# A change to a kernel

A Trainium2 kernel in Tile. Each change is traced through the code before it is run; then its result is given, and at the end why.

## The reference

~~~python
import numpy as np
def setup_inputs():
    batch, heads, seq, dim = 8, 12, 512, 64
    return {
        "Q": np.random.randn(batch, heads, seq, dim).astype(np.float32),
        "K": np.random.randn(batch, heads, seq, dim).astype(np.float32),
        "V": np.random.randn(batch, heads, seq, dim).astype(np.float32),
    }
def reference(Q: np.ndarray, K: np.ndarray, V: np.ndarray) -> np.ndarray:
    Q_feat = np.maximum(0, Q)
    K_feat = np.maximum(0, K)
    KV = np.einsum('bhkd,bhkv->bhdv', K_feat, V)
    K_sum = np.sum(K_feat, axis=2)
    numerator = np.einsum('bhqd,bhdv->bhqv', Q_feat, KV)
    denominator = np.einsum('bhqd,bhd->bhq', Q_feat, K_sum)
    return (numerator / (denominator[:, :, :, None] + 1e-10)).astype(np.float32)
import numpy as _np_drawn
_drawn = setup_inputs
def setup_inputs():
    _np_drawn.random.seed(103631162)
    return _drawn()
~~~

## The kernel

This version passes the check below.

~~~python
from concourse import mybir
import concourse.bass as bass
import concourse.tile as tile
def kernel_body(
    tc: tile.TileContext,
    Q: bass.AP,
    K: bass.AP,
    V: bass.AP,
    out: bass.AP,
):
    nc = tc.nc
    B, H, S, D = Q.shape
    assert D == 64
    P = 128
    D1, D4 = D + 1, D + 4
    R = S * 4 // P
    RQ = 2 * R
    U = RQ // 2
    NO = B * H // 8
    assert NO * 8 == B * H and R == 16
    RING = 6
    NOUT = 11
    RUNS = (1,) * 11
    HEAD = 5
    fp32 = mybir.dt.float32
    bf16 = mybir.dt.bfloat16
    Act = mybir.ActivationFunctionType
    Alu = mybir.AluOpType
    PE, PL, VE, AC, SP = nc.tensor, nc.gpsimd, nc.vector, nc.scalar, nc.sync
    def view(X):
        return X.rearrange("b h s d -> (b h s d)").rearrange("(n p f) -> n p f", p=P, f=RQ * D)
    Qr, Kr, Vr, Or = view(Q), view(K), view(V), view(out)
    def sb(name, shape, dt):
        return nc.alloc_sbuf_tensor(name, shape, dt)[:]
    handles = []
    def sems(*names):
        new = [nc.alloc_semaphore(n) for n in names]
        handles.extend(new)
        return new
    ident = sb("ident", [P, P], bf16)
    ident32 = sb("ident32", [P, P], fp32)
    mask_k = sb("mask_k", [P, 2], fp32)
    mask_v = sb("mask_v", [P, 2], fp32)
    mask_h = sb("mask_h", [P, 8, 2], fp32)
    k_all = sb("k_all", [P, RING, RQ, D], bf16)
    v_all = sb("v_all", [P, RING, RQ, D], bf16)
    q_all = sb("q_all", [P, RING + 1, U * P], bf16)
    o_sb = [sb(f"o_sb{i}", [P, RQ, D], fp32) for i in range(NOUT)]
    k8, v8 = o_sb[0], o_sb[1]
    q_sb = sb("q_sb", [P, U, P], bf16)
    qt_sb = sb("qt_sb", [P, U, P], bf16)
    kf = [sb(f"kf{i}", [P, R, 2, D], bf16) for i in range(2)]
    vo_all = sb("vo", [P, 2, R, 2, D4], bf16)
    vo = [vo_all[:, i] for i in range(2)]
    kvd = sb("kvd", [P, 8, 2 * D1], bf16)
    ot = sb("ot", [P, U, 8, 16], fp32)
    own = sb("own", [P, U, 8, 2], fp32)
    den = sb("den", [P, RQ], fp32)
    rec = [sb(f"rec{i}", [P, RQ], fp32) for i in range(2)]
    ps_kv = nc.alloc_psum_tensor("ps_kv", [P, 2, 512], fp32)[:]
    ps_q = [nc.alloc_psum_tensor(f"ps_q{i}", [P, 512], fp32)[:] for i in range(2)]
    ps_o = [nc.alloc_psum_tensor(f"ps_o{i}", [P, 1024], fp32)[:] for i in range(2)]
    ps_den = ps_q[1][:, 0:256].rearrange("p (u h c) -> p u h c", u=U, h=8)
    ID, STG, PR0, PR1, DEN, NRM0, NRM1, DV = sems(
        "id", "stg", "pr0", "pr1", "den", "nrm0", "nrm1", "dv")
    VC, KVD, OT = sems("vc", "kvd", "ot")
    CQ0, CQ1, CK0, CK1, CB0, CB1, CD, CO0, CO1 = sems(
        "cq0", "cq1", "ck0", "ck1", "cb0", "cb1", "cd", "co0", "co1")
    landed = {}
    ALL, LAST = sems("all", "last")
    stored = [sems(f"st{o}")[0] if o + NOUT < NO else ALL if o < NO - 2 else LAST for o in range(NO)]
    def land(name):
        landed[name], = sems(name)
        return landed[name]
    PE.addr_align(256, offset=0, max_nops=0)
    with tc.tile_critical(no_gpsimd_drain=True):
        SP.dma_start(out=k8.rearrange("p r d -> p (r d)"), in_=Kr[0]).then_inc(land("k0"), 16)
        AC.dma_start(out=v8.rearrange("p r d -> p (r d)"), in_=Vr[0]).then_inc(land("v0"), 16)
    tc.close()
    tc.compile()
    PL.dma_start(out=q_all[:, RING], in_=Qr[0], single_packet=True).then_inc(land("q0"), 16)
    run_of = {0: 0}
    def slot(o):
        return (o - 1) % RING if o > 0 else RING
    def load(o, n):
        last, to = o + n - 1 - RING, slot(o)
        for X, tile_, c, freed in ((Kr, k_all, "k", PR1), (Vr, v_all, "v", VC), (Qr, q_all, "q", None)):
            if last > 0 and freed:
                PL.wait_ge(freed, last + 1)
            t = tile_ if c == "q" else tile_.rearrange("p n r d -> p n (r d)")
            PL.dma_start(out=t[:, to:to + n], in_=X[o:o + n].rearrange("n p f -> p n f"),
                         single_packet=True).then_inc(land(f"{c}{o}"), 16)
        for i in range(o, o + n):
            run_of[i] = o
    def store(eng, o):
        eng.wait_ge(NRM1, o + 2)
        kw = {"single_packet": True} if eng is PL else {}
        eng.dma_start(out=Or[o], in_=o_sb[(o + 2) % NOUT].rearrange("p r d -> p (r d)"), **kw).then_inc(stored[o], 16)
    PL.memset(ident, 0.0).then_inc(ID, 1)
    PL.wait_ge(ID, 1)
    PL.affine_select(out=ident, in_=ident, compare_op=Alu.not_equal, fill=1.0, base=0,
                     pattern=[[-1, P]], channel_multiplier=1).then_inc(ID, 1)
    o, done = 1, 0
    for n in RUNS:
        while done < o + n - 1 - RING - HEAD + 1:
            store(PL, done)
            done += 1
        load(o, n)
        o += n
    assert o == NO
    for i in range(done, NO - 2):
        store(PL, i)
    for i in range(NO - 2, NO):
        store(SP, i)
    seen = set()
    def arrived(eng, c, o):
        s = landed[f"{c}{run_of[o]}"]
        if (eng.engine, s.num) not in seen:
            seen.add((eng.engine, s.num))
            eng.wait_ge(s, 16)
    def back(j):
        for v in range(8):
            t = PE.transpose(ps_o[j][:, P * v:P * v + P], ot[:, 8 * j + v].rearrange("p h c -> p (h c)"), ident32)
        t.then_inc((CB0, CB1)[j], 1)
    def turn(i):
        PE.wait_ge(STG, i)
        for j in range(2):
            if j:
                PE.wait_ge(DEN, i)
            dst = ps_q[j].bitcast(bf16).rearrange("p (u f) -> p u f", u=U // 2)
            for u in range(U // 2):
                t = PE.transpose(dst[:, u], q_sb[:, j * (U // 2) + u], ident)
            t.then_inc((CQ0, CQ1)[j], 1)
        for g in range(2):
            if g == 0:
                PE.wait_ge(VC, i)
            PE.wait_ge((PR0, PR1)[g], i)
            for r in range(R):
                for half in range(2):
                    rows = slice(64 * half, 64 * half + 64)
                    t = PE.matmul(ps_kv[:, half, 0:2 * (D + 2)].rearrange("p (t d) -> p t d", t=2),
                                  kf[g][rows, r].rearrange("p s d -> p (s d)"), vo[g][rows, r, :, 1:D4 - 1],
                                  start=(g == 0 and r == 0), stop=(g == 1 and r == R - 1), skip_group_check=True)
            t.then_inc((CK0, CK1)[g], 1)
        PE.wait_ge(OT, i)
        back(0)
        back(1)
        PE.wait_ge(KVD, i)
        for u in range(U):
            t = PE.matmul(ps_den[:, u], qt_sb[:, u], kvd[:, :, 0:2 * D1:2 * D1 - 1],
                          start=True, stop=True, skip_group_check=True)
        t.then_inc(CD, 1)
        q = qt_sb.rearrange("p u (h c) -> p u h c", h=8)
        for j in range(2):
            PE.wait_ge((NRM0, NRM1)[j], i)
            ps = ps_o[j].rearrange("p (h u c) -> p h u c", h=4, u=U)
            for h in range(4):
                t = PE.matmul(ps[:, h], kvd[:, 4 * j + h, 1:2 * D + 1], q[:, :, 4 * j + h, :],
                              start=True, stop=True, skip_group_check=True)
            t.then_inc((CO0, CO1)[j], 1)
    with PE.Fori(1, NO + 2) as i:
        turn(i)
    def v_rows(o, g):
        rows = slice(R * g, R * g + R)
        return v_all[:, slot(o), rows] if o > 0 else v8[:, rows]
    def k_rows(o, g):
        rows = slice(R * g, R * g + R)
        return k_all[:, slot(o), rows] if o > 0 else k8[:, rows]
    def v_scalar(o):
        arrived(AC, "v", o)
        if o == 0:
            AC.wait_ge(ID, 5)
        AC.activation(vo[0][:, :, 1, 2:D + 2], v_rows(o, 0), Act.Copy, scale=mask_v[:, 1:2]).then_inc(VC, 1)
    v_scalar(0)
    for o in range(NO):
        for j in range(2):
            AC.wait_ge((CQ0, CQ1)[j], o + 1)
            AC.activation(qt_sb[:, j * (U // 2):(j + 1) * (U // 2)],
                          ps_q[j].bitcast(bf16).rearrange("p (u f) -> p u f", u=U // 2), Act.Relu)
        AC.wait_ge(CK1, o + 1)
        for s in range(2):
            for c in range(2):
                t = AC.copy(
                    kvd[64 * c:64 * c + 64, s::2, c * D1:c * D1 + D1].rearrange("p (g t) d -> p g t d", t=2),
                    ps_kv[64 * s:64 * s + 64, :, 0:2 * (D + 2)].rearrange(
                        "p g (t d) -> p g t d", t=2)[:, :, :, c:c + D1])
        t.then_inc(KVD, 1)
        if o + 1 < NO:
            v_scalar(o + 1)
        for j in range(2):
            AC.wait_ge((CO0, CO1)[j], o + 1)
            t = AC.copy(ot[:, :, 4 * j:4 * j + 4],
                        ps_o[j].rearrange("p (h u c) -> p u h c", h=4, u=U))
        t.then_inc(OT, 1)
    AC.wait_ge(KVD, NO)
    AC.wait_ge(VC, NO)
    AC.sem_inc(KVD, 1)
    AC.sem_inc(VC, 1)
    def prep(o, g):
        arrived(VE, "k", o)
        for s in range(2):
            VE.tensor_scalar(kf[g][:, :, s, :], k_rows(o, g), scalar1=0.0,
                             scalar2=mask_k[:, s:s + 1], op0=Alu.max, op1=Alu.mult)
        arrived(VE, "v", o)
        for t in range(1 + g):
            if t and o:
                VE.wait_ge(DV, 2 * o + DV0)
            x = VE.tensor_scalar(vo[g][:, :, t, 2:D + 2], v_rows(o, g), scalar1=mask_v[:, t:t + 1],
                                 scalar2=None, op0=Alu.mult)
        x.then_inc((PR0, PR1)[g], 1)
    def stage(o):
        arrived(VE, "q", o)
        VE.tensor_copy(q_sb.rearrange("p u f -> p (u f)"), q_all[:, slot(o)]).then_inc(STG, 1)
    def norm(o):
        dst = o_sb[(o + 2) % NOUT]
        if o >= NOUT:
            VE.wait_ge(stored[o - NOUT], 16)
        if o == NO - 1:
            VE.wait_ge(DV, 2 * o + 2 + DV0)
        if o == NOUT - 1:
            VE.wait_ge(VC, 1)
        for j in range(2):
            rs = slice(R * j, R * j + R)
            VE.wait_ge((CB0, CB1)[j], o + 2)
            VE.tensor_tensor(dst[:, rs], ps_o[j].rearrange("p (r d) -> p r d", d=D),
                             rec[o % 2][:, rs].unsqueeze(2).to_broadcast([P, R, D]),
                             op=Alu.mult).then_inc((NRM0, NRM1)[j], 1)
    def denominators(o):
        VE.wait_ge(CD, o + 1)
        VE.scalar_tensor_tensor(
            own.rearrange("p u h c -> p u (h c)"), ps_den.rearrange("p u h c -> p u (h c)"), 1e-10,
            mask_h.rearrange("p h c -> p (h c)").unsqueeze(1).to_broadcast([P, U, 16]),
            op0=Alu.add, op1=Alu.mult).then_inc(DEN, 1)
        VE.wait_ge(DEN, o + 2)
        VE.tensor_reduce(out=den.rearrange("p (u c) -> p u c", c=2), in_=own.rearrange("p u h c -> p u c h"),
                         op=Alu.add, axis=mybir.AxisListType.X).then_inc(DV, 1)
        VE.wait_ge(DV, 2 * o + 1 + DV0)
        VE.reciprocal(rec[o % 2], den).then_inc(DV, 1)
    VE.memset(kvd.rearrange("p h d -> p (h d)").bitcast(fp32), 0.0).then_inc(DEN, 1)
    VE.memset(ot.rearrange("p u h c -> p (u h c)"), 0.0).then_inc(OT, 1)
    VE.wait_ge(ID, 2)
    VE.tensor_copy(ident32, ident).then_inc(ID, 1)
    VE.wait_ge(ID, 3)
    VE.tensor_reduce(out=mask_v, in_=ident32.rearrange("p (a t b) -> p t a b", a=2, t=2),
                     op=Alu.add, axis=mybir.AxisListType.XY).then_inc(ID, 1)
    VE.tensor_reduce(out=mask_k, in_=ident32.rearrange("p (t s b) -> p s t b", t=4, s=2),
                     op=Alu.add, axis=mybir.AxisListType.XY).then_inc(NRM0, 1)
    VE.tensor_reduce(out=mask_h, in_=ident32.rearrange("p (h b) -> p h b", h=8).unsqueeze(2).to_broadcast([P, 8, 2, 16]),
                     op=Alu.add, axis=mybir.AxisListType.X).then_inc(NRM1, 1)
    VE.wait_ge(ID, 4)
    VE.tensor_copy(vo_all.rearrange("p g r t d -> p (g r) t d")[:, :, :, 1:D4 - 1][:, :, :, 0:D + 2:D1],
                   mask_v.unsqueeze(1).unsqueeze(3).to_broadcast([P, 2 * R, 2, 2])).then_inc(ID, 1)
    DV0 = 0
    VE.wait_ge(ID, 5)
    prep(0, 0)
    prep(0, 1)
    stage(0)
    for o in range(NO):
        if o + 1 < NO:
            VE.wait_ge(CK0, o + 1)
            prep(o + 1, 0)
            stage(o + 1)
        if o > 0:
            norm(o - 1)
        denominators(o)
        if o + 1 < NO:
            prep(o + 1, 1)
    for s in (STG, PR0, PR1):
        VE.wait_ge(s, NO)
        VE.sem_inc(s, 1)
    norm(NO - 1)
    SP.wait_ge(CO1, NO + 1)
    SP.wait_ge(ALL, 16 * (NOUT - 2))
    SP.wait_ge(LAST, 32)
    used = sorted(s.num for s in handles)
    assert used == list(range(used[0], used[-1] + 1))
    SP.sem_clear(range(used[0], used[-1] + 1))
_INS = ['Q', 'K', 'V']
_OUTS = [((8, 12, 512, 64), 'float32')]
def kernel(**inputs):
    import numpy as _np
    import concourse.bacc as _bacc
    import concourse.tile as _tile
    from concourse import mybir as _mybir
    from concourse.bass_utils import run_bass_kernel_spmd as _run
    nc = _bacc.Bacc("TRN2", target_bir_lowering=False, num_devices=1)
    arrays, args = {}, []
    for name in _INS:
        a = _np.ascontiguousarray(inputs[name])
        if a.dtype.kind in "iu":
            a = a.astype(_np.int64)
        arrays[f"in_{name}_dram"] = a
        args.append(nc.dram_tensor(f"in_{name}_dram", a.shape, _mybir.dt.from_np(a.dtype), kind="ExternalInput").ap())
    for i, (shape, dtype) in enumerate(_OUTS):
        dt = _mybir.dt.from_np(_np.dtype(dtype))
        args.append(nc.dram_tensor(f"out_{i}_dram", shape, dt, kind="ExternalOutput").ap())
    with _tile.TileContext(nc) as tc:
        kernel_body(tc, *args)
    r = _run(nc, [arrays], core_ids=[0])
    got = tuple(r.results[0][f"out_{i}_dram"] for i in range(len(_OUTS)))
    return got[0]
~~~

## The check

Each version is built for the chip and then run in the instruction-level simulator with its race detector on. The run must end, and the outputs must be finite and agree with the reference within bounds. A version can fail by a data race, a semaphore race, a deadlock, NaN or inf, wrong values, a read of memory that it has not written, or a refusal by the build. The simulator fills memory that was never written with NaN and refuses most reads of bytes that still belong to an earlier tile. Tile gives a tile its slot at its first write; tiles of one tag take their slots in the order in which the code first writes them, while other ready work may be reordered; a deadlock over slots is found when the kernel is built. The race detector takes semaphore waits and drains, with what follows from them, as order. Queue order serves between TensorE's matmuls and transposes, except in the row-tile case below; on another engine it does not order a compute instruction's write after an earlier compute instruction's read, whatever the distance. It also counts as data races, when nothing orders them, two engines on one PSUM bank and 32-partition quadrant, reads included; two matmuls from different row tiles of one tiling mode into one bank and quadrant; and two Pool instructions in which different Q7 cores both read or both write the same 16 partitions, the cores being counted from each operand's start partition. A wait on an engine's compute instruction covers its earlier compute instructions. Most reads of SBUF or PSUM bytes last written under another tensor's name are refused, padding included.

## Change 1, to the kernel above

~~~diff
--- before.py
+++ after.py
@@ -122,7 +122,7 @@
         for v in range(8):
             t = PE.transpose(ps_o[j][:, P * v:P * v + P], ot[:, 8 * j + v].rearrange("p h c -> p (h c)"), ident32)
         t.then_inc((CB0, CB1)[j], 1)
-    def turn(i):
+    def into(i):
         PE.wait_ge(STG, i)
         for j in range(2):
             if j:
@@ -142,6 +142,9 @@
                                   kf[g][rows, r].rearrange("p s d -> p (s d)"), vo[g][rows, r, :, 1:D4 - 1],
                                   start=(g == 0 and r == 0), stop=(g == 1 and r == R - 1), skip_group_check=True)
             t.then_inc((CK0, CK1)[g], 1)
+    def turn(i):
+        with PE.If(i < NO + 1):
+            into(i)
         PE.wait_ge(OT, i)
         back(0)
         back(1)
~~~

### Trace

1. Hunk 1 renames the first half of `turn` to `into(i)`. That half holds the STG, DEN, VC and PR0/PR1 waits, the transposes into `ps_q`, the matmuls into `ps_kv`, and the CQ0/CQ1 and CK0/CK1 increments. Hunk 2 adds a new `turn` that calls `into(i)` only under `PE.If(i < NO + 1)`. `back`, the `ps_den` matmuls and the `ps_o` matmuls stay unconditional.

2. Trip counts: B*H = 96, so NO = 12, and `PE.Fori(1, NO + 2)` gives i = 1..13. Trips 1..12 satisfy i < 13 and keep the old instruction order; only trip 13 skips `into`. Operand legality does not change, since no operand is new. The printed code uses `PE.Fori` but never `PE.If`; whether the builder accepts that form is not shown, and nothing printed speaks against it.

3. Does anyone need the increments lost in trip 13? CQ0, CQ1, CK0 and CK1 now end at 12. ScalarE waits `(CQ0, CQ1)[j], o + 1` and `CK1, o + 1`, at most 12 at o = 11. VectorE waits `CK0, o + 1` only while o + 1 < 12, so at most 11. No waiter is starved.

4. Can trip 13 finish? OT gets 1 from the memset plus 12 from ScalarE, 13 in all. KVD gets 12 plus `AC.sem_inc(KVD, 1)`, also 13. NRM0 and NRM1 get 1 at setup plus one per norm; norm(11) brings 13 after CB0/CB1 reach 13, which `back` supplies. The chain back, norm(11), CO1 = 13, SP has no cycle.

5. Waits that left trip 13: STG >= 13, DEN >= 13, VC >= 13, PR0 >= 13 and PR1 >= 13. DEN counts 1 from the `kvd` memset, then one per denominators, so denominators(o) brings o + 2; the skipped DEN >= 13 stood for denominators(11). That instruction reads `ps_den`, which is `ps_q[1][:, 0:256]`, on VectorE. Question: does trip 13 still write `ps_den`, and does another wait cover that read?

6. The write remains: after `PE.wait_ge(KVD, i)` the U = 16 matmuls go to `ps_den[:, u]` with i = 13. In a middle trip, i = 6, the DEN >= 6 wait in `into` covers denominators(4), and those matmuls rewrite the area only after it. At i = 12 DEN >= 12 covers denominators(10). At i = 13 the waits ahead of the matmuls are only OT >= 13 and KVD >= 13.

7. Does either one bring VectorE's order along? Both reach 13 by ScalarE increments. ScalarE waits on ID 5 at the start, then only on CQ, CK, CO, KVD and VC; the last two are its own, the others come from TensorE. TensorE's own latest VectorE wait is NRM1 >= 12 in trip 12, which is norm(10). In the VectorE loop at o = 11, `norm(o - 1)` precedes `denominators(o)`, so norm(10) says nothing about denominators(11). The wait for NRM0 >= 13 that would cover it stands after the `ps_den` matmuls.

8. So denominators(11), released by CD >= 12, reads `ps_den` while the trip 13 matmuls write the same bytes, with no semaphore path between them. TensorE must go through the ScalarE copies and `back` first, which likely gives VectorE time, but that is timing. The Trainium skill's PSUM page says TensorE and VectorE on one bank and quadrant at once are a collision, to be guarded by semaphores. The new values equal the old ones (`kvd` and `qt_sb` unchanged), yet the accesses are unordered all the same.

9. Other places: `back` in trip 13 writes `ps_o`, last read by ScalarE (covered by OT 13) and by VectorE in norm(10) (covered by NRM 12). `ps_kv` and `ps_q[0]` get no write in trip 13.

10. At the end, `SP.sem_clear` follows CO1 >= 13. The STG, PR0 and PR1 bumps precede norm(11) on VectorE, and NRM1 reaches TensorE before CO1. VC differs: `AC.sem_inc(VC, 1)` follows the KVD bump on ScalarE, and with VC >= 13 skipped no one waits for it. The clear is therefore unordered with that increment, a second fault, met later than step 8.

11. Weighing: no deadlock and unchanged values in all likelihood. The missing DEN wait leaves the trip 13 `ps_den` write unordered with VectorE's last read on every schedule, and a detector that works from waits should report it before the VC clear is reached. The forecast is a data race on `ps_q1`, with the VC semaphore race as the runner-up.

Verdict before the run: it fails with a data race (chance of passing: 4 in 100).

### Result

The version failed with a data race.

~~~text
PsumBankConflict: PSUM bank conflict (core 0): PE WRITE(ps_q1) and the earlier DVE READ(ps_q1) both use PSUM bank 3, partitions 0-31, and nothing orders them: the earlier instruction is DVE instruction #159 and engine PE is only synchronized with DVE instructions through #158.
Prior Instruction I-778 : DVE TensorScalarPtr wait:S[cd]>=12 out=[dt.float32@own_set:[[256, 128], [1, 256]]] in=[dt.float32@ps_q1_set:[[512, 128], [1, 256]], 0.0000000001, dt.float32@mask_h_set:[[16, 128], [0, 16], [1, 16]]] op0=AluOpType.add reverse0=False op1=AluOpType.mult reverse1=False apply_transpose=False is_tensor_scalar_addr=False is_scalar_tensor_tensor=True is_tensor_tensor_scan=False negate_second_output=False  update:S[den]++1
Current Instruction I-288 :  PE Matmult wait:S[kvd]>=R[PE_PE_tile_linear_relu_attention_kernel_fori_176_i_snap_179] out=[dt.float32@ps_q1_set:[[512, 128], [1, 16]]] in=[dt.bfloat16@kvd_set:[[1040, 128], [130, 8], [129, 2]], dt.bfloat16@qt_sb_set:[[2048, 128], [1, 128]]] start_tensor_calc=True stop_tensor_calc=True tile_size=(128, 128) tile_position=(0, 0) 
~~~

## Trying a fix

Steps 5 to 8 found it: DVE #159 is denominators(11) with CD >= 12, and PE, synchronized through #158, rewrites ps_q1 in trip 13. The `ps_den` matmuls need their own DEN wait. Step 10's unawaited VC bump goes, with the equally unneeded STG, PR0 and PR1 bumps.

~~~diff
--- before.py
+++ after.py
@@ -150,4 +150,5 @@
         back(1)
         PE.wait_ge(KVD, i)
+        PE.wait_ge(DEN, i)
         for u in range(U):
             t = PE.matmul(ps_den[:, u], qt_sb[:, u], kvd[:, :, 0:2 * D1:2 * D1 - 1],
@@ -197,7 +198,5 @@
         t.then_inc(OT, 1)
     AC.wait_ge(KVD, NO)
-    AC.wait_ge(VC, NO)
     AC.sem_inc(KVD, 1)
-    AC.sem_inc(VC, 1)
     def prep(o, g):
         arrived(VE, "k", o)
@@ -269,7 +268,4 @@
         if o + 1 < NO:
             prep(o + 1, 1)
-    for s in (STG, PR0, PR1):
-        VE.wait_ge(s, NO)
-        VE.sem_inc(s, 1)
     norm(NO - 1)
     SP.wait_ge(CO1, NO + 1)
~~~

DEN reaches 13 only with denominators(11), which needs just CD >= 12 from trip 12, so the wait closes the race without a cycle. STG, PR0, PR1 and VC now end at 12, all awaited by TensorE in trip 12, before CO1 reaches 13 and the clear runs. KVD keeps its bump for trip 13. The remaining risk is an ordering that one of the removed waits supplied; OT, DV, NRM0 and NRM1 appear to cover the later accesses. Chance of passing: 88 in 100.

The patched version passed the check.

The run confirms that the patched version builds and passes; it was not run on a chip. The patch cures the fault: `PE.wait_ge(DEN, i)` puts `denominators(11)` before the trip 13 write. In trips 1 to 12 it repeats a wait of `into`, so it adds order only in trip 13, and the skip stays. Neither the removal of the VC bump nor that of the STG, PR0 and PR1 bumps was tested alone.

## Why change 1 failed

The deciding rule is in the check and the Trainium skill's PSUM page: guard by bank and quadrant with semaphores. Before the change, trip 13 still ran `PE.wait_ge(DEN, i)` inside the block, and that protected `ps_den`.

On a chip an overlap would raise the collision error and spoil the read. ScalarE copies and 16 transposes lie between, so whether the two overlap there is not run.

The trace in hindsight. Steps 5 to 8 decided it: the lost DEN >= 13, the `ps_den` write that remains, and norm(10) as the last order all match the message.

Step 7 is false in "then only on CQ, CK, CO, KVD and VC": ScalarE also waits through `arrived(AC, "v", o)`. The last of those loads follows Pool waits that reach at most prep(5, 1), by PR1 >= 6, and norm(0), by NRM1 >= 2, both long before `denominators(11)`, so the finding holds.

Step 2's open doubt about `PE.If` is settled, since the failing version built and its matmul in trip 13 was checked. Step 10's VC fault, `AC.sem_inc(VC, 1)` unordered with the clear, was never reported by a run; the patched version drops that increment and so lacks it.

To carry over. When a loop's extra last trip is made to skip a block, list each wait in the block and check whether any read, write or semaphore clear that still runs in that trip or after it depended on it. Here the `ps_den` write in trip 13 had relied on a DEN wait placed earlier, before the transposes into `ps_q[1]`, the tensor of which `ps_den` is a view.
